# A change to a kernel

A Trainium2 kernel in raw Bass. Each change is traced through the code before it is run; then its result is given, and at the end why.

## The inputs

From the reference program:

~~~python
D_MODEL = 1024
BATCH = 1
SEQ = 1024
DEPTH = 1
DEC_BATCH = 1
DEC_SEQ = 32
PAST_LEN = 1024
CHUNK = 64
N_META = 16
HEAD_DIM = 64
FOX_HEADS = 8
SB_HEADS = 8
FOX_WIDTH = FOX_HEADS * HEAD_DIM
SB_WIDTH = SB_HEADS * HEAD_DIM
Q_BLOCK = 128
NORM_EPS = 1e-6
MASK_VALUE = -1e30
PEER_HEADS = 8
PEER_N_KEYS = 128
PEER_N_EXPERTS = PEER_N_KEYS * PEER_N_KEYS
PEER_DK = 256
PEER_HALF = PEER_DK // 2
PEER_TOPK = 16
PEER_BLOCK = 256
IN_SIZES = (FOX_WIDTH, FOX_WIDTH, FOX_WIDTH, FOX_HEADS, SB_WIDTH, SB_WIDTH, SB_WIDTH, D_MODEL, D_MODEL)
IN_WIDTH = sum(IN_SIZES)
SPLIT_POINTS = tuple(int(s) for s in np.cumsum(IN_SIZES)[:-1])
kernel_name = "gated_fox_stickbreak_peer_stream_step"
_drawn_inputs = setup_inputs
def setup_inputs(seed: int = 0) -> dict:
    key = jax.random.key(seed)
    ks = jax.random.split(key, 24)
    nrm = lambda k, shape, s=1.0: jax.random.normal(k, shape, jnp.float32) * s
    cache_len = N_META + PAST_LEN
    return {
        "x_prompt": nrm(ks[0], (BATCH, SEQ, D_MODEL)),
        "x_sample": nrm(ks[1], (DEC_BATCH, DEC_SEQ, D_MODEL)),
        "cache_fox_k": nrm(ks[2], (DEPTH, DEC_BATCH, cache_len, FOX_HEADS, HEAD_DIM)),
        "cache_fox_v": nrm(ks[3], (DEPTH, DEC_BATCH, cache_len, FOX_HEADS, HEAD_DIM)),
        "cache_fox_logf": jax.nn.log_sigmoid(2.0 + nrm(ks[4], (DEPTH, DEC_BATCH, cache_len, FOX_HEADS), 0.5)),
        "cache_sb_k": nrm(ks[5], (DEPTH, DEC_BATCH, cache_len, SB_HEADS, HEAD_DIM)),
        "cache_sb_v": nrm(ks[6], (DEPTH, DEC_BATCH, cache_len, SB_HEADS, HEAD_DIM)),
        "meta_tokens": nrm(ks[7], (N_META, D_MODEL)),
        "norm_mix": 1.0 + nrm(ks[8], (DEPTH, D_MODEL), 0.02),
        "w_in": nrm(ks[9], (DEPTH, D_MODEL, IN_WIDTH), D_MODEL ** -0.5),
        "b_forget": 2.0 + nrm(ks[10], (DEPTH, FOX_HEADS), 0.1),
        "fox_q_norm": 1.0 + nrm(ks[11], (DEPTH, HEAD_DIM), 0.02),
        "fox_k_norm": 1.0 + nrm(ks[12], (DEPTH, HEAD_DIM), 0.02),
        "w_o_fox": nrm(ks[13], (DEPTH, FOX_WIDTH, D_MODEL), FOX_WIDTH ** -0.5),
        "w_o_sb": nrm(ks[14], (DEPTH, SB_WIDTH, D_MODEL), SB_WIDTH ** -0.5),
        "w_out": nrm(ks[15], (DEPTH, D_MODEL, D_MODEL), D_MODEL ** -0.5),
        "norm_ffn": 1.0 + nrm(ks[16], (DEPTH, D_MODEL), 0.02),
        "w_peer_q": nrm(ks[17], (DEPTH, D_MODEL, PEER_HEADS * PEER_DK), D_MODEL ** -0.5),
        "peer_sub_keys_1": nrm(ks[18], (DEPTH, PEER_N_KEYS, PEER_HALF), PEER_HALF ** -0.5),
        "peer_sub_keys_2": nrm(ks[19], (DEPTH, PEER_N_KEYS, PEER_HALF), PEER_HALF ** -0.5),
        "expert_u": nrm(ks[20], (DEPTH, PEER_N_EXPERTS, D_MODEL), D_MODEL ** -0.5),
        "expert_v": nrm(ks[21], (DEPTH, PEER_N_EXPERTS, D_MODEL), PEER_HEADS ** -0.5),
    }
def setup_inputs(seed=0):
    import zlib
    import numpy as np
    out = dict(_drawn_inputs(seed))
    spreads = {}
    factors = {'cache_fox_logf': 74.27,
     'norm_mix': 2.693,
     'fox_q_norm': 5.33,
     'fox_k_norm': 3.129,
     'norm_ffn': 4.852}
    for name, (base, spread) in spreads.items():
        noise = np.random.default_rng([zlib.crc32(name.encode()), seed]).standard_normal(out[name].shape)
        drawn = base * np.exp(spread * noise) if base else spread * noise
        out[name] = __import__('jax').numpy.asarray(drawn.astype(out[name].dtype))
    for name, factor in factors.items():
        out[name] = (out[name] * factor).astype(out[name].dtype)
    return out
~~~

## The kernel

This version passes the check below. Parts that the changes do not touch are left out, as marked.

~~~python
from contextlib import ExitStack
import concourse.bass as bass
from concourse import mybir
F32 = mybir.dt.float32
F32R = mybir.dt.float32r
BF16 = mybir.dt.bfloat16
U32 = mybir.dt.uint32
ALU = mybir.AluOpType
ACT = mybir.ActivationFunctionType
AX = mybir.AxisListType
P = 128
D = 1024
KD = D // P
HEADS = 8
DH = 64
WID = HEADS * DH
META = 16
NP = META + 1024
NS = 32
PAST = META + 1024
KS = PAST + NS
# ... lines 22 to 24 left out
SAMPLES = TILES - 1
EPS = 1e-6
MASK = -1e30
KINDS = 2
BANK = 512
START = 1
NK = 128
TOPK = 16
WIDE = 3
NARROW = 4
CELLS = WIDE * TOPK + (TOPK - WIDE) * NARROW
PAIRS = HEADS // 2
PW = 2 * DH
# ... lines 38 to 41 left out
WAVES = (((0, 1),), ((2, 3),), ((4, 5),), ((6, 7),), ((8,),))
CHUNKS = 16
NW = 4
CW = 4 * BANK
ARENA = 22640
def rows_of(t):
    return P if t != SAMPLES else LAST
# ... lines 49 to 60 left out
def store_rows(eng, dests, src, t, sem):
    parts = row_parts(t)
    for which, r0, n, at in parts:
        eng.dma_start(dests[which][at:at + n, :], src[r0:r0 + n, :]).then_inc(sem, 16)
# ... lines 65 to 73 left out
COLS = 10
NT = 4
SCRATCH = ("q_fox", "k_fox", None, "q_sb", "k_sb")
NEW = [(0, 1, SAMPLES), (2, 3, 4), (5, 6, 7), (), ()]
ABREAST = 3
# ... lines 79 to 83 left out
class Projections:
    def __init__(self):
        self.staged, self.normed, self.turned = {}, {}, {}
        self.s_stored, self.t_stored = {}, {}
        self.all_staged, self.all_turned, self.all_normed, self.all_s, self.all_t = [], [], [], [], []
        staged = normed = turned = 0
        slots, banks = [0] * 2 * ABREAST, [0] * NT
        for g, tiles in enumerate(NEW):
# ... lines 92 to 133 left out
        self.first, self.end, self.first_pair = [], [], []
# ... lines 135 to 160 left out
        self.turns, at = [], 0
# ... lines 162 to 172 left out
        self.tiles = [sum(subs, ()) for subs in WAVES]
# ... lines 174 to 187 left out
        self.rest = range(SAMPLES * LOTS - LEFT, ALL_SLOTS // LOT)
# ... lines 189 to 209 left out
def stream(nc, io, dram, keep, consts):
    plan = Plan()
    proj = Projections()
# ... lines 213 to 218 left out
    with ExitStack() as ctx:
        sb = lambda n, s, d=F32: ctx.enter_context(nc.sbuf_tensor(n, s, d))
        sem = lambda n: ctx.enter_context(nc.semaphore(n))
# ... lines 222 to 240 left out
        g_mix = sb("g_mix", [P, KD])
        gam = sb("gam", [P, 2, DH])
        bf = sb("bf", [P, HEADS])
        wff = sb("wff", [P, KD, HEADS])
        carry = sb("carry", [HEADS, 1])
        arena = sb("arena", [P, ARENA])
        at = [0]
        def carve(*shape):
            n = 1
            for x in shape:
                n *= x
            at[0] += n
            assert at[0] <= ARENA, at[0]
            flat = arena[:, at[0] - n:at[0]]
            if len(shape) == 1:
                return flat
            names = "abcd"[:len(shape)]
            return flat.rearrange(f"p ({' '.join(names)}) -> p {' '.join(names)}", **{x: y for x, y in zip(names[1:], shape[1:])})
        at[0] = ARENA - KINDS * (KS + 10 * PW + 2 * P)
        kt0 = [carve(KS) for _ in range(KINDS)]
# ... lines 261 to 270 stand in the diff
        at[0] = 0
        wring = [carve(CW) for _ in range(NW)]
        gates_at = at[0]
        gate = [carve(KINDS, D) for _ in range(2)]
        ot = carve(KD, 2 * P)
# ... lines 276 to 290 stand in the diff
        cell, late, turned_by = carve(HEADS, TOPK), carve(HEADS, TOPK), carve(2, HEADS, TOPK).bitcast(U32)
        picked_e = carve(2, HEADS, TOPK)
        rows_f = carve(NK)
        sm = carve(2, HEADS)
        xt = ot
        at[0] = gates_at
        stage = [carve(BANK) for _ in range(4)]
        sq = carve(BANK)
        tst = [carve(BANK) for _ in range(2)]
        ss, rstd = carve(ABREAST), carve(ABREAST)
        hs = carve(ABREAST, 3, HEADS)
        ffz, ffa, logf = carve(ABREAST, HEADS), carve(ABREAST, HEADS), carve(ABREAST, HEADS)
        assert at[0] <= gates_at + 2 * KINDS * D
        at[0] = gates_at + 2 * KINDS * D + KD * 2 * P
        lt = carve(1 + 3 * P)[0:HEADS]
        tst += [carve(BANK)]
        xt_third = carve(KD, P)
        stage += [carve(BANK) for _ in range(2)]
        assert at[0] <= ARENA - KINDS * (KS + 10 * PW + 2 * P)
        tst += [xh[0][:, 0:BANK]]
        ct = xh[1][0:HEADS, 0:1 + 3 * P]
        xr = xh + [arena[:, ARENA - D:ARENA]]
        ls, cs = carve(KS)[0:HEADS], carve(KS)[0:HEADS]
        assert at[0] <= ARENA - D
        pv = ctx.enter_context(nc.psum_tensor("pv", [P, D], F32))
# ... lines 316 to 320 left out
        xt_in, xg_ready = sem("xt_in"), sem("xg_ready")
        xr_in = [sem(f"xr_in{i}") for i in range(ABREAST)]
        rows_sq, ms_ready, rt_ready, rstd_ready = sem("rows_sq"), sem("ms_ready"), sem("rt_ready"), sem("rstd_ready")
        proj_ready, staged = sem("proj_ready"), sem("staged")
        hms, hrt, normed = sem("hms"), sem("hrt"), sem("normed")
        col_turned, col_turned_out = sem("col_turned"), sem("col_turned_out")
        s_stored = [sem(f"s_stored{i}") for i in range(2 * ABREAST)]
        t_stored = [sem(f"t_stored{i}") for i in range(NT)]
        v_stored, c_stored = sem("v_stored"), sem("c_stored")
        ff_ready, ff_mag, ff_log = sem("ff_ready"), sem("ff_mag"), sem("ff_log")
        logf_ready, lt_ready, lt_out = sem("logf_ready"), sem("lt_ready"), sem("lt_out")
        c_ready, cq_ready, cq_out = sem("c_ready"), sem("cq_ready"), sem("cq_out")
# ... lines 333 to 336 left out
        piece_taken = [sem(f"piece_taken{k}") for k in range(KINDS)]
# ... lines 338 to 344 left out
        chunk_in = [sem(f"chunk_in{i}") for i in range(NW)]
# ... lines 346 to 354 left out
        q_ready, q_out = sem("q_ready"), sem("q_out")
        s_made, s_ready, s_used = sem("s_made"), sem("s_ready"), sem("s_used")
        picked = sem("picked")
# ... lines 358 to 376 left out
        def wave_heads(g):
            return g * HEADS
        def banks_before(g):
            return PAIRS * plan.tiles[g][0]
        def tiles_to(g):
            return sum(len(x) for x in NEW[:g])
# ... lines 383 to 386 left out
        def chunk_no(g, c):
            return 2 * cols_to(g) + g * CHUNKS + c - (0 if NEW[g] else 2 * COLS)
        def wait_chunk_used(eng, n):
# ... lines 390 to 392 left out
            if c < 2 * COLS:
                if c % 2:
                    eng.wait_ge(proj_ready, proj.staged[g, c // 2, len(NEW[g]) - 1])
# ... lines 396 to 400 left out
            if c >= 8:
                eng.wait_ge(q_ready, wave_heads(g) + c - 7)
            elif c % 2 == 0:
                eng.wait_ge(chunk_used, used + COLS + c // 2 + 1)
# ... lines 405 to 408 left out
        with nc.Block() as block:
            @block.sync
            def _(sp):
                def load_pair(i):
                    g, sub, hp = plan.pairs[i]
                    if i >= 2:
                        sp.wait_ge(summed_up, plan.pair_last[i - 2] + 1)
                    rows = slice(hp * PW, (hp + 1) * PW)
                    t0, n = sub[0], len(sub)
                    for k, (q, key, v_p, v_s, key_past, v_past) in enumerate((
                            (dram["q_fox"], dram["k_fox"], io["fv_p"], io["fv_s"], io["cache_fox_k_t"], io["cache_fox_v"]),
                            (dram["q_sb"], dram["k_sb"], io["sv_p"], io["sv_s"], io["cache_sb_k_t"], io["cache_sb_v"]))):
                        b = i % 2
                        here = lambda dst, src: sp.dma_start(dst, src).then_inc(pair_in[b], 16)
                        if sub[0] != SAMPLES:
                            w = keys_of(sub[-1])
                            here(qt[k][b][:, 0:n * P], q[rows, META + t0 * P:META + (t0 + n) * P])
                            here(kt[k][b][:, 0:w], key[rows, 0:w])
                            here(vt[k][b][:, 0:t0 + n, :], v_p[META:w, rows].rearrange("(j p) n -> p j n", p=P))
                            here(vt[k][b][0:META, 8, :], v_p[0:META, rows])
                        else:
                            here(qt[k][b][:, 0:NS], q[rows, NP:T])
                            here(kt[k][b][:, 0:PAST], key_past[rows, :])
                            here(kt[k][b][:, PAST:KS], key[rows, NP:T])
                            here(vt[k][b][:, 0:8, :], v_past[META:PAST, rows].rearrange("(j p) n -> p j n", p=P))
                            here(vt[k][b][0:META, 8, :], v_past[0:META, rows])
                            here(vt[k][b][0:NS, 9, :], v_s[:, rows])
                def load_ck(i):
                    g, sub, h = plan.cks[i]
                    if i >= 3:
                        sp.wait_ge(minimum, plan.kind_no[plan.ck_last[i - 3]] + 1)
                    w, r = keys_of(sub[-1]), query_rows(sub[0])
                    src = dram["c_p"] if sub[0] != SAMPLES else dram["c_s"]
                    sp.dma_start(ck[i % 3][0:r, 0:w], src[h:h + 1, 0:w].to_broadcast([r, w])).then_inc(ck_in[i % 3], 16)
                def load_chunk(g, c):
                    n = chunk_no(g, 2 * COLS + c)
                    wait_chunk_used(sp, n - NW)
                    sp.dma_start(wring[n % NW], io["w_stream"][c]).then_inc(chunk_in[n % NW], 16)
                def load_half(g, c):
                    n = chunk_no(g, c)
                    if n >= NW:
                        wait_chunk_used(sp, n - NW)
                    src = io["w_main"][c % 2 * 4 * P:(c % 2 + 1) * 4 * P, c // 2 * BANK:(c // 2 + 1) * BANK]
                    sp.dma_start(wring[n % NW].rearrange("p (k n) -> p k n", k=4),
                                 src.rearrange("(k p) n -> p k n", p=P)).then_inc(chunk_in[n % NW], 16)
# ... lines 454 to 463 left out
                def load_turned(g):
                    for ti, t in enumerate(NEW[g][:2]):
                        r = rows_of(t)
                        sp.dma_start(xt[:, :, ti * P:ti * P + r],
                                     io["x_t"][:, first_row(t):first_row(t) + r].rearrange("(k p) n -> p k n", p=P)).then_inc(xt_in, 16)
                def load_third(g):
                    t = NEW[g][2]
                    sp.dma_start(xt_third[:, :, 0:rows_of(t)],
                                 io["x_t"][:, first_row(t):first_row(t) + rows_of(t)].rearrange("(k p) n -> p k n", p=P)).then_inc(xt_in, 16)
                def load_straight(g):
                    for ti, t in enumerate(NEW[g]):
                        r = rows_of(t)
                        sp.dma_start(xr[ti][0:r], io["x"][first_row(t):first_row(t) + r, :]).then_inc(xr_in[ti], 16)
# ... lines 477 to 482 stand in the diff
                    sp.wait_ge(logf_ready, g + 1)
                    for ti, t in enumerate(NEW[g]):
                        store_rows(sp, (io["logf_p"], io["logf_s"]), logf[:, ti, :], t, v_stored)
                    sp.wait_ge(c_ready, g + 2)
                    if g:
                        t, n = NEW[g][0], 3 * P
                        sp.dma_start(dram["c_p"][:, META + t * P:META + t * P + n], ct[:, 1:1 + n]).then_inc(c_stored, 16)
                    else:
                        sp.dma_start(dram["c_p"][:, 0:META + 2 * P], ct[:, 1:1 + META + 2 * P]).then_inc(c_stored, 16)
                        sp.dma_start(dram["c_s"], cs).then_inc(c_stored, 16)
                def project(g):
                    if g:
# ... lines 495 to 502 stand in the diff
                        load_third(g)
                        load_half(g, 0)
                        load_half(g, 1)
                        load_straight(g)
# ... lines 507 to 515 left out
                    for c in range(COLS):
                        for n in (2 * c + NW, 2 * c + 1 + NW):
                            if n < 2 * COLS:
                                load_half(g, n)
                        if c == 6:
                            store_forget(g)
                        if c == 7 and g:
                            for i in range(NT):
                                sp.wait_ge(t_stored[i], proj.all_t[g][i])
                            for ti in range(len(NEW[g])):
# ... lines 526 to 531 stand in the diff
                    for i in range(2 * ABREAST):
                        sp.wait_ge(s_stored[i], proj.all_s[g][i])
                    sp.wait_ge(v_stored, 16 * (tiles_to(g + 1) + 1))
                    sp.wait_ge(c_stored, 16 * (g + 2))
                for g, tiles in enumerate(plan.tiles):
# ... lines 537 to 548 stand in the diff
                    for c in range(NW):
                        load_chunk(g, c)
                    for ti, t in enumerate(tiles):
                        r = query_rows(t)
                        sp.dma_start(gate[ti][0:r], dram["gates"][first_row(t):first_row(t) + r, :].rearrange("p (k n) -> p k n", k=KINDS)).then_inc(gates_in[ti], 16)
# ... lines 554 to 557 left out
                    for c in range(NW, 8 + NW):
                        if c == NW + 4:
# ... lines 560 to 566 left out
                    for c in range(8 + NW, CHUNKS):
# ... lines 568 to 571 left out
            def _(pool):
# ... lines 573 to 582 left out
                def store_tile(t):
                    r = query_rows(t)
                    pool.wait_ge(ended, t + 1)
                    at = t * P
# ... lines 587 to 611 left out
            def _(pe):
                def scores(n):
                    g, pair, cki, hp, hh, t, ti, tj, k = plan.units[n]
# ... lines 615 to 617 left out
                    pe.wait_ge(pair_in[pair % 2], plan.pair_loaded[pair])
# ... lines 619 to 630 left out
                def turn(n, group):
                    g, pair, cki, hp, hh, t, ti, tj, k = plan.units[n]
# ... lines 633 to 642 left out
                def values(n):
                    g, pair, cki, hp, hh, t, ti, tj, k = plan.units[n]
# ... lines 645 to 692 left out
                def merge(g):
# ... lines 694 to 707 left out
                    def project_outputs(c):
                        pe.wait_ge(ot_out, tiles[-1] + 1)
                        for k in range(KINDS):
                            n = chunk(c * 2 + k)
                            pe.wait_ge(chunk_in[n % NW], 16 * (n // NW + 1))
# ... lines 713 to 732 left out
                    def project_merged(c):
                        pe.wait_ge(mt_out, tiles[-1] + 1)
                        for half in range(2):
                            n = chunk(4 + c * 2 + half)
                            pe.wait_ge(chunk_in[n % NW], 16 * (n // NW + 1))
# ... lines 738 to 756 left out
                    def queries(h):
# ... lines 758 to 760 left out
                        pe.wait_ge(chunk_in[n % NW], 16 * (n // NW + 1))
                        if h >= 2:
                            pe.wait_ge(q_out, wave_heads(g) + h - 1)
# ... lines 764 to 768 left out
                        mm.then_inc(q_ready, 1)
                    def scores_of(h):
                        pe.wait_ge(q_out, wave_heads(g) + h + 1)
# ... lines 772 to 802 left out
                def project(g):
# ... lines 804 to 810 left out
                    def column_half(c, half):
                        n = chunk_no(g, 2 * c + half)
                        pe.wait_ge(chunk_in[n % NW], 16 * (n // NW + 1))
                        w = wring[n % NW].rearrange("p (k n) -> p k n", k=4)
                        for ti, t in enumerate(tiles):
                            r = rows_of(t)
                            if half == 0 and proj.behind(g, c, ti):
                                pe.wait_ge(staged, proj.behind(g, c, ti))
# ... lines 819 to 821 left out
                            if half:
                                mm.then_inc(proj_ready, 1)
                        if half == 0:
                            mm.then_inc(chunk_used, 1)
                    def turn_column(c, ti):
                        n, r = proj.turned[g, c, ti], rows_of(tiles[ti])
                        if c < 2:
                            pe.wait_ge(normed, proj.normed[g, c, ti])
                        else:
                            pe.wait_ge(staged, proj.staged[g, c, ti])
                        if n:
                            pe.wait_ge(col_turned_out, n)
# ... lines 834 to 842 left out
                    def turn_sums():
                        pe.wait_ge(c_ready, g + 2)
                        at = 1 if g else 1 + META
# ... lines 846 to 849 left out
                    if g:
                        pe.wait_ge(s_used, banks_before(g))
                        pe.wait_ge(q_out, wave_heads(g))
                    pe.wait_ge(xg_ready, (KD + 1) * (g + 1))
                    for c in range(COLS):
# ... lines 855 to 869 left out
                for g in range(len(WAVES)):
                    if NEW[g]:
                        project(g)
                    else:
                        pe.wait_ge(s_used, banks_before(g))
# ... lines 875 to 880 stand in the diff
                    merge(g)
                for b in plan.rest:
                    background(b - 1)
                background(plan.rest[-1])
                fold()
            @block.scalar
            def _(act):
                step = Chain(act, act_step)
                def magnitudes(n):
                    g, pair, cki, hp, hh, t, ti, tj, k = plan.units[n]
# ... lines 891 to 905 left out
                def probabilities(n):
                    g, pair, cki, hp, hh, t, ti, tj, k = plan.units[n]
# ... lines 908 to 930 left out
                def take_output(n):
                    g, pair, cki, hp, hh, t, ti, tj, k = plan.units[n]
# ... lines 933 to 957 left out
                def behind(step):
                    for i, b in enumerate(plan.lots.get(step, ())):
                        if i:
                            diagonals(b - 1)
# ... lines 962 to 972 stand in the diff
                            probabilities(n0 + s)
                        if s >= 2:
                            take_output(n0 + s - 2)
                        if s + 2 < units:
# ... lines 977 to 981 left out
                def merge(g):
# ... lines 983 to 989 left out
                    def take_merged():
                        for ti, t in enumerate(tiles):
                            r = query_rows(t)
                            act.wait_ge(m_turned, t + 1)
                            nc.scalar.activation(mt[:, :, ti * P:ti * P + r], pturn[:, :, 0:r], ACT.Copy).then_inc(mt_out, 1)
# ... lines 995 to 1011 left out
                    def take_queries(h):
                        act.wait_ge(q_ready, wave_heads(g) + h + 1)
# ... lines 1014 to 1017 left out
                        nc.scalar.activation(qh[h % 2][:, :, 0:width], pb[:, 4 + h % 2, :].rearrange("p (a q) -> p a q", a=2)[:, :, 0:width],
                                             ACT.Copy).then_inc(q_out, 1)
# ... lines 1020 to 1037 left out
                def project(g):
                    tiles = NEW[g]
                    def turn_out_column(c, ti):
                        n, r = proj.turned[g, c, ti], rows_of(tiles[ti])
                        act.wait_ge(col_turned, n + 1)
                        if n >= NT:
                            act.wait_ge(t_stored[n % NT], proj.t_stored[n - NT])
                        nc.scalar.activation(tst[n % NT].rearrange("p (g t) -> p g t", g=4)[:, :, 0:r],
                                             pt.rearrange("p (g t) -> p g t", g=4)[:, :, 0:r], ACT.Copy,
                                             scale=DH ** -0.5 if c in (0, 3) else 1.0).then_inc(col_turned_out, 1)
                    def store_column(c):
                        for ti, t in enumerate(tiles):
                            r, sem = rows_of(t), s_stored[proj.slot(g, c, ti)]
                            row = stage[proj.slot(g, c, ti)]
                            if c == 1:
                                act.wait_ge(normed, proj.normed[g, c, ti])
                                store_rows(act, (io["fk_p"], io["fk_s"]), row, t, sem)
                            elif c in (2, 4, 5):
                                act.wait_ge(staged, proj.staged[g, c, ti])
                                store_rows(act, {2: (io["fv_p"], io["fv_s"]), 4: (io["sk_p"], io["sk_s"]), 5: (io["sv_p"], io["sv_s"])}[c],
                                           row, t, sem)
                            elif c >= 6:
                                act.wait_ge(staged, proj.staged[g, c, ti])
                                act.dma_start(dram["gates"][first_row(t):first_row(t) + r, (c - 6) * BANK:(c - 5) * BANK], row[0:r]).then_inc(sem, 16)
                    def store_turned(c):
                        for ti, t in enumerate(tiles):
                            n = proj.turned[g, c, ti]
                            act.wait_ge(col_turned_out, n + 1)
# ... lines 1066 to 1068 left out
                    def take_column(c, ti):
                        r, slot = rows_of(tiles[ti]), proj.slot(g, c, ti)
                        act.wait_ge(proj_ready, proj.staged[g, c, ti])
                        if c >= 2:
                            if c - 2 in QK:
                                act.wait_ge(col_turned, proj.turned[g, c - 2, ti] + 1)
                            if proj.s_stored[g, c - 2, ti]:
                                act.wait_ge(s_stored[slot], proj.s_stored[g, c - 2, ti])
                        nc.scalar.activation(stage[slot][0:r], pb[0:r, proj.bank(g, c, ti), :], ACT.Sigmoid if c >= 6 else ACT.Copy,
                                             scale=rstd[0:r, ti:ti + 1]).then_inc(staged, 1)
                    def roots(c):
                        for ti, t in enumerate(tiles):
                            r = rows_of(t)
                            act.wait_ge(hms, proj.normed[g, c, ti])
                            nc.scalar.activation(hs[0:r, ti, 1, :], hs[0:r, ti, 0, :], ACT.Sqrt).then_inc(hrt, 1)
                    def logs():
                        act.wait_ge(ff_mag, tiles_to(g + 1))
# ... lines 1086 to 1089 left out
                    def take_logs():
# ... lines 1091 to 1094 left out
                        else:
                            nc.scalar.activation(lt[:, 1 + META:1 + META + 2 * P], pf[0:HEADS, 0:2 * P], ACT.Copy).then_inc(lt_out, 1)
                            nc.scalar.activation(ls[:, PAST:KS], pf[0:HEADS, 2 * P:2 * P + NS], ACT.Copy).then_inc(lt_out, 1)
# ... lines 1098 to 1104 left out
                    for ti, t in enumerate(tiles):
                        r = rows_of(t)
                        act.wait_ge(ms_ready, tiles_to(g) + ti + 1)
                        nc.scalar.activation(rstd[0:r, ti:ti + 1], ss[0:r, ti:ti + 1], ACT.Sqrt).then_inc(rt_ready, 1)
                    act.wait_ge(rstd_ready, tiles_to(g + 1))
# ... lines 1110 to 1141 left out
            def _(dve):
# ... lines 1143 to 1148 left out
                def invert(n):
                    g, pair, cki, hp, hh, t, ti, tj, k = plan.units[n]
# ... lines 1151 to 1155 left out
                def exponents(n):
                    g, pair, cki, hp, hh, t, ti, tj, k = plan.units[n]
# ... lines 1158 to 1184 left out
                def weigh(b):
# ... lines 1186 to 1191 left out
                    nc.vector.tensor_tensor(w[:], gel[b % 2][:], lot_gates(b), ALU.mult).then_inc(weighted, 1)
# ... lines 1193 to 1195 left out
                    for k in range(b * LOT, (b + 1) * LOT):
# ... lines 1197 to 1203 left out
                        nc.vector.scalar_tensor_tensor(out=held[t % 2][:], in0=v, scalar=w[:, k % LOT:k % LOT + 1], in1=held[t % 2][:],
                                                       op0=ALU.mult, op1=ALU.add).then_inc(summed, 1)
# ... lines 1206 to 1213 left out
                    ins.then_inc(ended, 1)
                def lots(step):
                    for b in plan.lots.get(step, ()):
                        dot(b)
# ... lines 1218 to 1225 stand in the diff
                            exponents(n0 + s + 1)
                        if inside:
                            lots(("attend", g, s))
                def top16(values, scores, left, index):
# ... lines 1230 to 1255 left out
                def pick_experts(t, ti, part):
# ... lines 1257 to 1272 left out
                    elif part == 3:
                        nc.vector.tensor_tensor(ex[0:r], sc[0:r], sc[0:r, :, 0:1].to_broadcast([r, HEADS, TOPK]), ALU.subtract).then_inc(shifted, 1)
# ... lines 1275 to 1278 left out
                        mark(nc.vector.scalar_tensor_tensor(out=turned_by[0:r, 0], in0=late[0:r], scalar=float(WIDE * (NARROW - TOPK)),
                                                            in1=cell[0:r], op0=ALU.mult, op1=ALU.add))
                        last = mark(nc.vector.tensor_scalar(turned_by[0:r, 1], late[0:r], -2.0, 4.0, ALU.mult, ALU.add))
# ... lines 1282 to 1291 left out
                    else:
                        numbers(r, 1)
                        last = mark(nc.vector.scalar_tensor_tensor(out=rows_f[0:r], in0=picked_e[0:r, 0].rearrange("p h k -> p (h k)"),
                                                                   scalar=float(NK), in1=picked_e[0:r, 1].rearrange("p h k -> p (h k)"),
                                                                   op0=ALU.mult, op1=ALU.add))
# ... lines 1297 to 1299 left out
                        last = mark(nc.vector.tensor_reduce(sm[0:r, 0], ex[0:r], AX.X, ALU.add))
                        dve.wait_ge(picked, last)
                        last = mark(nc.vector.reciprocal(sm[0:r, 1], sm[0:r, 0]))
                        dve.wait_ge(picked, last)
                        last = mark(nc.vector.tensor_tensor(gw[0:r, t % 4].rearrange("p (h k) -> p h k", h=HEADS), ex[0:r],
# ... lines 1305 to 1310 stand in the diff
                                                        iota16_b[0:r].unsqueeze(1).unsqueeze(1).to_broadcast(grid), ALU.is_equal))
                    dve.wait_ge(picked, last)
                    last = mark(nc.vector.tensor_tensor(hit[0:r], hit[0:r], idf[0:r, i].unsqueeze(2).to_broadcast(grid), ALU.mult))
                    dve.wait_ge(picked, last)
                    for half in (8, 4, 2):
                        last = mark(nc.vector.tensor_tensor(hit[0:r, :, :, 0:half], hit[0:r, :, :, 0:half], hit[0:r, :, :, half:2 * half], ALU.add))
                        dve.wait_ge(picked, last)
                    last = mark(nc.vector.tensor_tensor(picked_e[0:r, i].unsqueeze(3), hit[0:r, :, :, 0:1], hit[0:r, :, :, 1:2], ALU.add))
                    dve.wait_ge(picked, last)
                def merge(g):
                    tiles = plan.tiles[g]
                    def merge_rows(c):
                        cols = slice(c * BANK, (c + 1) * BANK)
                        for ti, t in enumerate(tiles):
# ... lines 1325 to 1327 left out
                            for k in range(KINDS):
                                ins = nc.vector.tensor_tensor(gate[ti][0:r, k, cols], gate[ti][0:r, k, cols], pb[0:r, ti * 2 + k, :], ALU.mult)
# ... lines 1330 to 1333 left out
                            nc.vector.tensor_tensor(gate[ti][0:r, 0, cols], gate[ti][0:r, 0, cols], gate[ti][0:r, 1, cols],
                                                    ALU.add).then_inc(merged, 1)
                    def add_rows(c):
                        cols = slice(c * BANK, (c + 1) * BANK)
# ... lines 1338 to 1342 left out
                    def norm():
                        dve.wait_ge(g_in, 16 * (g + 1))
                        for ti, t in enumerate(tiles):
                            r = query_rows(t)
                            dve.wait_ge(h_sq, t + 1)
                            nc.vector.tensor_scalar(st[0:r, 1:2], st[0:r, 0:1], 1.0 / D, EPS, ALU.mult, ALU.add).then_inc(h_ms, 1)
# ... lines 1349 to 1351 left out
                            nc.vector.tensor_tensor(nr[t % 3][0:r], nr[t % 3][0:r], g_row[0:r], ALU.mult).then_inc(nr_ready, 1)
                    for s, name in enumerate(merge_steps(tiles)):
# ... lines 1354 to 1356 left out
                            add_rows(name[1])
                        elif name[0] == "norm":
                            norm()
                        elif name[0] == "queries" and name[2]:
                            pick_halves(g, *name[2])
# ... lines 1362 to 1367 stand in the diff
                nc.vector.tensor_reduce(sel[:], ident[:].rearrange("p (s t) -> p t s", s=4), AX.X, ALU.add).then_inc(sel_made, 1)
                def project(g):
                    tiles = NEW[g]
                    def head_norms(c):
                        for ti, t in enumerate(tiles):
                            r = rows_of(t)
                            row = stage[proj.slot(g, c, ti)][0:r]
                            dve.wait_ge(staged, proj.staged[g, c, ti])
                            step(nc.vector.tensor_tensor(sq[0:r], row, row, ALU.mult))
                            step(nc.vector.tensor_reduce(hs[0:r, ti, 0, :], sq[0:r].rearrange("p (h d) -> p h d", h=HEADS), AX.X, ALU.add))
                            nc.vector.tensor_scalar(hs[0:r, ti, 0, :], hs[0:r, ti, 0, :], 1.0 / DH, EPS, ALU.mult, ALU.add).then_inc(hms, 1)
                        for ti, t in enumerate(tiles):
                            r = rows_of(t)
                            by_head = stage[proj.slot(g, c, ti)][0:r].rearrange("p (h d) -> p h d", h=HEADS)
                            dve.wait_ge(hrt, proj.normed[g, c, ti])
                            step(nc.vector.reciprocal(hs[0:r, ti, 2, :], hs[0:r, ti, 1, :]))
                            step(nc.vector.tensor_tensor(by_head, by_head, hs[0:r, ti, 2, :].unsqueeze(2).to_broadcast([r, HEADS, DH]), ALU.mult))
                            nc.vector.tensor_tensor(by_head, by_head, gam[0:r, c, :].unsqueeze(1).to_broadcast([r, HEADS, DH]),
                                                    ALU.mult).then_inc(normed, 1)
                    def forget():
                        dve.wait_ge(ff_ready, g + 1)
                        for ti, t in enumerate(tiles):
                            r = rows_of(t)
                            step(nc.vector.scalar_tensor_tensor(out=ffz[0:r, ti, :], in0=pf[0:r, ti * HEADS:(ti + 1) * HEADS],
                                                                scalar=rstd[0:r, ti:ti + 1], in1=bf[0:r, :], op0=ALU.mult, op1=ALU.add))
                            step(nc.vector.tensor_scalar(ffa[0:r, ti], ffz[0:r, ti], -1.0, None, ALU.mult))
                            nc.vector.tensor_tensor(ffa[0:r, ti], ffa[0:r, ti], ffz[0:r, ti], ALU.max).then_inc(ff_mag, 1)
                    def logs():
                        dve.wait_ge(ff_log, tiles_to(g + 1))
                        for ti, t in enumerate(tiles):
                            r = rows_of(t)
# ... lines 1399 to 1404 left out
                    def running_sums():
# ... lines 1406 to 1409 left out
                        nc.vector.tensor_tensor_scan(ct[:, 0:1 + n], one.to_broadcast([HEADS, 1 + n]), lt[:, 0:1 + n], 0.0,
                                                     ALU.mult, ALU.add).then_inc(c_ready, 1)
                        if not g:
                            nc.vector.tensor_tensor_scan(cs, one.to_broadcast([HEADS, KS]), ls, 0.0, ALU.mult, ALU.add).then_inc(c_ready, 1)
                        dve.wait_ge(c_ready, g + 2)
                        step(nc.vector.tensor_copy(carry[:], ct[:, n:n + 1]))
                    def take_sums():
                        dve.wait_ge(cq_ready, g + 1)
                        for ti, t in enumerate(tiles):
                            r = query_rows(t)
# ... lines 1420 to 1431 stand in the diff
                        nc.vector.tensor_scalar(ss[0:r, ti:ti + 1], ss[0:r, ti:ti + 1], 1.0 / D, EPS, ALU.mult, ALU.add).then_inc(ms_ready, 1)
                    for ti, t in enumerate(tiles):
                        r = rows_of(t)
                        dve.wait_ge(rt_ready, tiles_to(g) + ti + 1)
                        nc.vector.reciprocal(rstd[0:r, ti:ti + 1], rstd[0:r, ti:ti + 1]).then_inc(rstd_ready, 1)
                    dve.wait_ge(rstd_ready, tiles_to(g + 1))
                    if not g:
                        dve.wait_ge(small_in, 80)
                    for c in range(COLS):
# ... lines 1441 to 1452 left out
                for g in range(len(WAVES)):
                    if NEW[g]:
# ... lines 1455 to 1461 left out
def constants(nc, consts):
    with ExitStack() as ctx:
        made = ctx.enter_context(nc.semaphore("made"))
        with nc.Block() as block:
            @block.gpsimd
            def _(pool):
# ... lines 1468 to 1535 left out
    for n, shape, _ in OUTPUTS:
# ... lines 1537 to 1540 left out
~~~

## The check

Each version is built for the chip and then run in the instruction-level simulator with its race detector on. The run must end, and the outputs must be finite and agree with the reference within bounds. A version can fail by a data race, a semaphore race, a deadlock, NaN or inf, wrong values, a read of memory that it has not written, or a refusal by the build. The simulator fills memory that was never written with NaN and refuses most reads of bytes that still belong to an earlier tile.

## Change 1, to the kernel above

~~~diff
--- before.py
+++ after.py
@@ -261,10 +261,10 @@
         vt0 = [carve(10, PW) for _ in range(KINDS)]
         qt0 = [carve(2 * P) for _ in range(KINDS)]
         at[0] = 0
+        ck = [carve(KS) for _ in range(3)]
         kt = [[kt0[k], carve(KS)] for k in range(KINDS)]
         vt = [[vt0[k], carve(10, PW)] for k in range(KINDS)]
         qt = [[qt0[k], carve(2 * P)] for k in range(KINDS)]
-        ck = [carve(KS) for _ in range(3)]
         prob = [[carve(KS) for _ in range(2)] for _ in range(KINDS)]
         low = [carve(KS) for _ in range(2)]
         probt = [carve(10, P) for _ in range(2)]
@@ -276,15 +276,18 @@
         mt = carve(KD, 2 * P)
         top = [carve(2, HEADS, TOPK) for _ in range(2)]
         idx = [carve(2, HEADS, TOPK).bitcast(U32) for _ in range(2)]
+        assert at[0] <= ARENA - KINDS * (KS + 10 * PW + 2 * P) and 3 * KS <= 2 * CW
+        at[0] = max(gates_at, 3 * KS + KINDS * (KS + 10 * PW + 2 * P))
+        hit = carve(D).bitcast(BF16).rearrange("p (h a b) -> p h a b", h=HEADS, a=TOPK)
         idf = carve(HEADS, TOPK).bitcast(BF16).rearrange("p h (a k) -> p (h a k)", a=2).rearrange("p (a h k) -> p a h k", a=2, h=HEADS)
         sc, ex, ci = carve(HEADS, TOPK), carve(HEADS, TOPK), carve(HEADS, TOPK).bitcast(U32)
+        assert at[0] <= gates_at + KINDS * D
         g_row = gate[1][:, 1, :]
         rest = [gate[0][:, 0, i * BANK:(i + 1) * BANK].rearrange("p (j n) -> p j n", j=4) for i in range(2)]
         qh = [gate[0][:, 1, i * BANK:(i + 1) * BANK].rearrange("p (a q) -> p a q", a=2) for i in range(2)]
         n2t = ot
-        hit = gate[0][:, 0, :].bitcast(BF16).rearrange("p (h a b) -> p h a b", h=HEADS, a=TOPK)
         cand = gate[1].rearrange("p k n -> p (k n)")[:, 0:HEADS * CELLS].rearrange("p (h n) -> p h n", h=HEADS)
-        rest2 = mt[:, :, 0:CELLS]
+        rest2 = gate[1].rearrange("p k n -> p (k n)")[:, D:D + HEADS * CELLS].rearrange("p (h n) -> p h n", h=HEADS)
         at[0] = gates_at + KINDS * D
         cab, caf = carve(2, HEADS, TOPK).bitcast(U32), carve(HEADS, TOPK).bitcast(BF16).rearrange(
             "p h (a k) -> p (h a k)", a=2).rearrange("p (a h k) -> p a h k", a=2, h=HEADS)
@@ -477,6 +480,7 @@
                 def load_rows(g):
                     sp.wait_ge(q_ready, wave_heads(g))
                     load_turned(g)
+                    load_third(g)
                     sp.wait_ge(h_stored, 16 * plan.tiles[g][0])
                     load_straight(g)
                 def store_forget(g):
@@ -495,8 +499,6 @@
                         load_rows(g)
                         for c in range(NW):
                             load_half(g, c)
-                        sp.wait_ge(named, plan.tiles[g][0])
-                        load_third(g)
                     else:
                         sp.dma_start(g_mix[:], io["norm_mix"]).then_inc(mix_in, 16)
                         load_turned(g)
@@ -526,6 +528,12 @@
                                 sp.wait_ge(s_stored[proj.slot(g, 4, ti)], proj.s_stored[g, 4, ti])
                                 sp.wait_ge(s_stored[proj.slot(g, 5, ti)], proj.s_stored[g, 5, ti])
                             load_pair(plan.first_pair[g])
+                    if g:
+                        sp.wait_ge(proj_ready, proj.staged[g, COLS - 2, len(NEW[g]) - 1])
+                        assert chunk_no(g, 0) % NW == 0
+                        sp.wait_ge(c_stored, 16 * (g + 2))
+                        load_ck(2 * plan.first_pair[g])
+                        load_ck(2 * plan.first_pair[g] + 1)
                     sp.wait_ge(proj_ready, proj.all_staged[g])
                     sp.wait_ge(col_turned_out, proj.all_turned[g])
                     sp.wait_ge(cq_out, tiles_to(g + 1))
@@ -537,12 +545,10 @@
                     if NEW[g]:
                         project(g)
                     else:
-                        sp.wait_ge(q_out, wave_heads(g))
-                        sp.wait_ge(named, tiles[0])
+                        sp.wait_ge(q_ready, wave_heads(g))
                     for i, pair in enumerate(plan.pairs):
-                        if pair[0] == g:
-                            if g == 0 or not NEW[g] or i != plan.first_pair[g]:
-                                load_pair(i)
+                        if pair[0] == g and (g == 0 or not NEW[g] or i != plan.first_pair[g]):
+                            load_pair(i)
                             load_ck(2 * i)
                             load_ck(2 * i + 1)
                     sp.wait_ge(o_out, plan.end[g])
@@ -875,6 +881,10 @@
                         pe.wait_ge(q_out, wave_heads(g))
                     if g == 0:
                         pe.wait_ge(sk_in, 32)
+                    if NEW[g]:
+                        pe.wait_ge(staged, proj.all_staged[g])
+                        pe.wait_ge(col_turned_out, proj.all_turned[g])
+                        pe.wait_ge(cq_out, tiles_to(g + 1))
                     i = plan.cks.index(next(x for x in plan.cks if x[0] == g))
                     pe.wait_ge(ck_in[i % 3], 16 * (i // 3 + 1))
                     attend(g)
@@ -962,11 +972,18 @@
                         gelus(b)
                 def attend(g):
                     n0, units = plan.first[g], plan.end[g] - plan.first[g]
+                    if NEW[g]:
+                        act.wait_ge(v_stored, 16 * (tiles_to(g + 1) + 1))
+                    else:
+                        act.wait_ge(named, plan.tiles[g][0])
                     nc.scalar.preload_act_table_set("natural_log_exp_and_others")
                     for s in range(-2, units + 2):
                         inside = 0 <= s < units
                         if inside:
                             ahead(("attend", g, s))
+                        if s == 1 and NEW[g]:
+                            for i in range(2 * ABREAST):
+                                act.wait_ge(s_stored[i], proj.all_s[g][i])
                         if 0 < s <= units:
                             turn_out(n0 + s - 1)
                         if inside:
@@ -1218,8 +1235,14 @@
                         weigh(b)
                 def attend(g):
                     n0, units = plan.first[g], plan.end[g] - plan.first[g]
+                    if NEW[g]:
+                        dve.wait_ge(v_stored, 16 * (tiles_to(g + 1) + 1))
+                        for i in range(ABREAST):
+                            dve.wait_ge(s_stored[i], proj.all_s[g][i])
                     for s in range(-2, units + 2):
                         inside = 0 <= s < units
+                        if s == 1 and NEW[g]:
+                            dve.wait_ge(s_stored[ABREAST], proj.all_s[g][ABREAST])
                         if 0 < s <= units:
                             invert(n0 + s - 1)
                         if 0 <= s + 1 < units:
@@ -1305,6 +1328,13 @@
                                                             sm[0:r, 1].unsqueeze(2).to_broadcast([r, HEADS, TOPK]), ALU.mult))
                         dve.wait_ge(picked, last)
                         dve.sem_inc(named, 1)
+                def scale_inputs(g):
+                    dve.wait_ge(xt_in, 16 * tiles_to(g + 1))
+                    for k in range(KD):
+                        nc.vector.tensor_scalar(xt[:, k, :], xt[:, k, :], g_mix[:, k:k + 1], None, ALU.mult).then_inc(xg_ready, 1)
+                    r = rows_of(NEW[g][2])
+                    third = xt_third[:, :, 0:r]
+                    nc.vector.tensor_tensor(third, third, g_mix[:].unsqueeze(2).to_broadcast([P, KD, r]), ALU.mult).then_inc(xg_ready, 1)
                 def numbers(r, i):
                     grid = [r, HEADS, TOPK, TOPK]
                     last = mark(nc.vector.tensor_tensor(hit[0:r], caf[0:r, i].unsqueeze(3).to_broadcast(grid),
@@ -1362,6 +1392,8 @@
                         elif name[0] == "halves":
                             pick_halves(g, *name[1])
                         elif name[0] == "experts":
+                            if name[1] == len(tiles) - 1 and name[2] == 0 and g + 1 < len(WAVES) and NEW[g + 1]:
+                                scale_inputs(g + 1)
                             pick_experts(tiles[name[1]], name[1], name[2])
                         lots(("merge", g, s))
                 step(nc.vector.memset(ones[:], 1.0))
@@ -1420,12 +1452,7 @@
                             nc.vector.tensor_copy(cq[0:r, t, :], pf[0:r, ti * HEADS:(ti + 1) * HEADS]).then_inc(cq_out, 1)
                     if not g:
                         dve.wait_ge(mix_in, 16)
-                    dve.wait_ge(xt_in, 16 * tiles_to(g + 1))
-                    for k in range(KD):
-                        nc.vector.tensor_scalar(xt[:, k, :], xt[:, k, :], g_mix[:, k:k + 1], None, ALU.mult).then_inc(xg_ready, 1)
-                    third = xt_third[:, :, 0:rows_of(tiles[2])]
-                    nc.vector.tensor_tensor(third, third, g_mix[:].unsqueeze(2).to_broadcast([P, KD, rows_of(tiles[2])]),
-                                            ALU.mult).then_inc(xg_ready, 1)
+                        scale_inputs(g)
                     for ti, t in enumerate(tiles):
                         r = rows_of(t)
                         dve.wait_ge(rows_sq, tiles_to(g) + ti + 1)
~~~

### Trace

1. Hunks in order.
- Carve: `ck` moves to the arena's start, ahead of `kt/vt/qt[..][1]`.
- Carve: `hit`, `idf`, `sc`, `ex`, `ci` move to `max(gates_at, ...)`; `rest2` moves from `mt` to the second half of `gate[1]`.
- SP `load_rows`: `load_third` joins it; the `named` wait before it goes.
- SP `project`: for g>0 the first two `load_ck` come after column 8.
- SP main loop: a wave without new tiles waits only `q_ready`; `q_out` and `named` go.
- PE: waits on `staged`, `col_turned_out`, `cq_out` before attend.
- ACT and DVE: waits on `v_stored`, `s_stored`, `named` in attend.
- DVE: `scale_inputs` is issued inside the previous merge.

2. Addresses, in 4-byte columns. KS = 1072 and `KINDS * (KS + 10 * PW + 2 * P)` = 2*2608 = 5216, so the high block starts at 22640-5216 = 17424. Attention side after the change: `ck` 0..3216, `kt[0][1]` to 4288, `kt[1][1]` to 5360, `vt[0][1]` to 6640, `vt[1][1]` to 7920, `qt[0][1]` 7920..8176, `qt[1][1]` 8176..8432. Then `prob` 8432..12720, `low` to 14864, `probt` to 17424, exactly full.

3. Merge side: `wring` 0..8192, gates 8192..12288, `ot` to 14336, `mt` to 16384, `top` to 16896, `idx` to 17408. The first assertion holds: 17408 <= 17424 and 3216 <= 4096. Then `at[0] = max(8192, 8432)`: `hit` 8432..9456 (2048 BF16 = 8*16*16), `idf` to 9584, `sc/ex/ci` to 9968, below 10240. No build refusal arises here.

4. `rest2` is at 11264..12064 (8*100). It lies on `g_row`, which `norm()` reads on DVE before the experts. It also lies on part of `picked_e` (11136..11392) and `rows_f` (11392..11520). Their printed accesses are on DVE with `picked` waits between dependent steps. The consumer of `rows_f` is in left-out lines 1297 to 1299, so that part stays open but unproven. `ss` for the next wave (11776) is written before `rows_sq`. Can ACT reach it while DVE uses `rest2`? ACT's exponential of the last tile would follow `shifted`, which comes after the candidate top-16, but its lines are left out.

5. Early `scale_inputs(g + 1)`. It waits `xt_in` at 16*tiles_to(g+1) in its own g: 96 for g = 1. SP loads two turned tiles and the third after `q_ready`, with no wait on DVE's experts before `load_third`; the printed code gives no cycle. `xt` is `ot`, whose reader was the query matmuls, finished at `q_ready`. `xt_third` 15233..16257 lies in `mt`, which `rest2` has vacated. Each pass increments `xg_ready` by 9, matching `(KD + 1) * (g + 1)`. For g = 0 the call follows `mix_in`. ACT's `take_column` into `stage` stays behind `rstd_ready`, which DVE issues after all of its experts, so the new `hit` is safe from those writes.

6. Early `load_ck` in `project(g)`. For g = 1 the indices are 8 and 9: `ck[2]` and `ck[0]`, within 0..3216. Chunk slots 0 and 1 cover 0..4096 and hold column 8's halves, since `chunk_no(g, 0) % NW == 0`. The wait `proj.staged[g, COLS - 2, ...]` says PE finished them; column 9 sits in slots 2 and 3, from 4096. `c_stored` at 16*(g+2) covers the DRAM source. The main loop skips the same two loads, so nothing is loaded twice. This closes.

7. New attend waits. `stage[0..2]` is 8192..9728 and `stage[3]` 9728..10240; `prob[0][0]` is 8432..9504 and `prob[0][1]` 9504..10576. DVE waits slots 0 to 2 first and slot 3 before s = 1. `stage[4..5]` (16257..17281) lies under `probt`, which `turn_out` would fill from s = 1, after ACT's wait for all slots. `tst` is covered by SP's `t_stored` waits before the early pair load in waves 1 and 2, since PE waits on `pair_in`. No fault is visible.

8. Waves without new tiles, g = 3 and 4. SP now has only `sp.wait_ge(q_ready, wave_heads(g))`, 24 for g = 3. Each wave has one sub and four pairs, so g = 3 has pairs 12 to 15. Pair 12 (b = 0) goes to the high block, clear of the moved `idf/sc/ex/ci`. Its `ck` 24 and 25 go to `ck[0]` and `ck[1]`. Pair 13 (b = 1) waits `summed_up` for pair 11, an attention pair of wave 2 that merge 2 already lies behind. `ck` 24 and 25 likewise wait on `minimum` of wave 2. So pair 13's DMAs start directly after `q_ready` = 24.

9. Which bytes does pair 13 write? `here(qt[k][b][:, 0:n * P], ...)` with k = 1, n = 2 writes 8176..8432. The wring part is free, as `q_ready` shows the last query matmul has read its weights. But 8192..8432 is also `gate[0][:, 0, 0:240]`, the start of `rest[0]`: its j = 0 and most of j = 1.

10. Is `rest[0]` finished at `q_ready` = 24? That increment comes from `mm.then_inc(q_ready, 1)` of head 7's queries in merge 2. `scores_of(7)` waits `q_out` for head 7, an ACT copy after that matmul. `banks_before` counts `PAIRS` score banks per tile and `rest` has four 128-wide rows, which fits two heads times two halves. On that reading the last head pair's scores for tiles 4 and 5 exist only after `q_ready` = 24, and DVE's top-16 of two banks then works through both `rest` buffers. The body of `pick_halves` is left out, but the carve names these scratch buffers and the "halves" steps follow the queries.

11. Does another wait order them? The removed `named` wait at `tiles[0]` did so, since `dve.sem_inc(named, 1)` ends each tile's experts. ACT's new `named` wait sits in ACT's attend and does not hold SP. The offset `max(gates_at, 3 * KS + ...)` moves `hit` beyond 8432 but leaves `rest` at 8192. `pair_in` guards only PE's read of the loaded data. The Trainium skill's DMA page puts semaphore waits on the issuing sequencer, so SP's own waits are all that hold this DMA. Nothing printed orders it with DVE.

12. The same meeting occurs for g = 4, where `qt[1][1][:, 0:NS]` writes 8176..8208 and overlaps 16 columns of `rest[0]`. Waves 1 and 2 escape: their b = 1 pair is loaded after projection, whose DVE work follows the experts.

13. Weighing. Carves, counts, early scaling and early decay loads hold in the printed lines. The weak place is pair 13's query load against `rest[0]`. The access is unordered whatever the timing, so a race detector would report it before values are compared. The uncertainty is the left-out indexing of `rest` and SP's left-out lines at the end of merge. The forecast is a data race.

Verdict before the run: it fails with a data race (chance of passing: 27 in 100).

### Result

The version failed with a data race.

~~~text
RaceCondition: Single-core race (core 0)
WRITE(arena) without proper synchronization with prior op READ(arena) which is DVE instruction #2638, but this WRITE is only synchronized with DVE instructions through #2588. The current op is SDMA packets on HWDGE queue of SP (qSPDynamicHW) engines 0,1,2,3,4,5,6,7,8,9,10,11,12,13,14,15 (#303 on engine 0).
Prior Instruction I-23695 : DVE MaxIndex wait:S[picked]>=685 out=[dt.uint32@arena_set+16968:[[22640, 128], [1, 8]]] in=[dt.float32@arena_set+16456:[[22640, 128], [1, 8]], dt.float32@arena_set+8192:[[22640, 128], [1, 128]]]  update:S[picked]++1
Current Instruction I-617 :  SP DMACopy out=[dt.float32@arena_set+8176:[[22640, 128], [1, 256]]] in=[dt.float32@scratch_q_sb_set+138000:[[1072, 128], [1, 256]]] queue=qSPDynamicHW mode=Copy oob_is_err=True cce_op=AluOpType.bypass single_packet=False ant_dge_precooked=True  update:S[pair_in1]+=16
~~~

## Trying a fix

Steps 8 to 11 found this fault. The message's SP write at arena 8176, 256 wide, is pair 13's `qt[1][1]`; DVE `MaxIndex` #2638 reads `rest[0]` at 8192, 128 wide, while SP is ordered only through #2588. A repair must hold odd pairs of waves 3 and 4 (step 12) for `named`.

~~~diff
--- before.py
+++ after.py
@@ -549,4 +549,6 @@
                     for i, pair in enumerate(plan.pairs):
                         if pair[0] == g and (g == 0 or not NEW[g] or i != plan.first_pair[g]):
+                            if not NEW[g] and i % 2:
+                                sp.wait_ge(named, tiles[0])
                             load_pair(i)
                             load_ck(2 * i)
~~~

Pairs 12 and 16 and their `ck` loads stay early, in bytes clear of DVE's scratch. Pairs 13 and 17 wait for `named` at 6 and 8, which DVE raises after all halves and experts of the previous merge. The original waited for the same counts before any pair, so a deadlock is unlikely, and no carve moves. The remaining risk is a later race, hidden so far, between attention scratch and merge scratch in wave 3 or 4. Chance of passing: 83 in 100.

The patched version passed the check.

The run confirms that a wait on `named` before pairs 13 and 17 removes the race, and the check reports none behind it; the patched version was not run on a chip. That `named` comes after every read of `rest` rests on left-out lines, and the passing run bears it out. It cures the fault but gives up the early start of pairs 13 and 17. "must hold odd pairs" is too strong: separating the bytes would also serve, and pairs 15 and 19 already wait on `summed_up` for pairs 13 and 17.

## Why change 1 failed

The deciding rule, from the message and the code, is that a write must be ordered after the earlier read of the same bytes, however late the write usually lands. Before the change the `named` wait gave that order, and `qt[1][1]` lay below 8192, clear of `rest`.

A chip would be exposed too (not run): the Trainium skill's DMA page has waits done only on the issuing sequencer, so queries could overwrite scores while their indices are sought.

The trace in hindsight. The forecast was right. Step 9 decided it by placing `qt[1][1]` at 8176..8432 over `rest[0]`; steps 8 and 11 gave pair 13 and the missing order.

Step 10 rested on the left-out body of `pick_halves` and on a guess that `rest` holds two heads times two halves. The result settles that a DVE read of `rest[0]` is not ordered before the load. By the `idx` carve the named read writes head 4's indices, so the unordered reads reach further back than the last head pair that step 10 relied on.

Step 4's doubt about `rest2`, `rows_f` and `ss` rested on left-out lines; the patched version leaves those carves alone and passes the simulator. The overlap of step 12 is the same fault in wave 4, and the same wait orders it.

To carry over. When a change moves a DMA destination in a shared arena or relaxes the wait before the DMA, intersect the byte range with every scratch view carved or sliced there, and check that the remaining waits order the write after the last earlier access to each view that it meets.
